# A change to a kernel

A Trainium2 kernel in raw Bass. Each change is traced through the code before it is run; then its result is given, and at the end why.

## The inputs

From the reference program:

~~~python
D_MODEL = 2048
BATCH = 1
SEQ = 256
DEPTH = 1
GRID_W = 64
CTX_LEN = 256
RWKV_HEADS = 16
RWKV_HEAD_DIM = 64
RWKV_WIDTH = RWKV_HEADS * RWKV_HEAD_DIM
DECAY_LORA = 96
ICL_LORA = 96
GATE_LORA = 64
RWKV_GN_EPS = 64e-5
GLA_HEADS = 4
GLA_KEY_DIM = 128
GLA_VAL_DIM = 256
GLA_QK_WIDTH = GLA_HEADS * GLA_KEY_DIM
GLA_V_WIDTH = GLA_HEADS * GLA_VAL_DIM
GLA_GATE_LORA = 16
GLA_TAU = 16.0
GLA_CHUNK = 64
GLA_NORM_EPS = 1e-5
D_FF_RAW = -(-8 * D_MODEL // 3)
D_FF = -(-D_FF_RAW // 256) * 256
NORM_EPS = 1e-6
RWKV_SPLITS = (RWKV_WIDTH, RWKV_WIDTH, RWKV_WIDTH, DECAY_LORA, DECAY_LORA, ICL_LORA, ICL_LORA, GATE_LORA)
GLA_SPLITS = (GLA_QK_WIDTH, GLA_QK_WIDTH, GLA_V_WIDTH, GLA_V_WIDTH, GLA_GATE_LORA, GLA_GATE_LORA)
RWKV_IN = sum(RWKV_SPLITS)
MIX_IN = RWKV_IN + sum(GLA_SPLITS)
N_IN = MIX_IN + 2 * D_MODEL
kernel_name = 'hybrid_rwkv7_gla_gated_dit_block'
~~~

The reference program's inputs, by name, type and shape:

~~~text
x: float32 [1, 256, 2048]
c: float32 [1, 2048]
ctx: float32 [1, 256, 2048]
c_ctx: float32 [2048]
ada_w: float32 [1, 2048, 12288]
ada_b: float32 [1, 12288]
norm_pre_mix: float32 [1, 2048]
norm_post_mix: float32 [1, 2048]
norm_pre_ffn: float32 [1, 2048]
norm_post_ffn: float32 [1, 2048]
w_in: float32 [1, 2048, 10720]
shift_mu: float32 [1, 3520]
rwkv_w0: float32 [1, 2, 1024]
rwkv_w2: float32 [1, 2, 96, 1024]
rwkv_a0: float32 [1, 2, 1024]
rwkv_a2: float32 [1, 2, 96, 1024]
rwkv_g2: float32 [1, 64, 1024]
rwkv_k_k: float32 [1, 1024]
rwkv_k_a: float32 [1, 1024]
rwkv_r_k: float32 [1, 16, 64]
rwkv_ln_g: float32 [1, 1024]
rwkv_ln_b: float32 [1, 1024]
w_rwkv_up: float32 [1, 1024, 2048]
gla_alpha_up: float32 [1, 2, 16, 512]
gla_alpha_b: float32 [1, 2, 512]
gla_norm_g: float32 [1, 1024]
w_gla_up: float32 [1, 1024, 2048]
w_out: float32 [1, 2048, 2048]
ffn_w_gate: float32 [1, 2048, 5632]
ffn_w_up: float32 [1, 2048, 5632]
ffn_w_down: float32 [1, 5632, 2048]
~~~

## The kernel

This version passes the check below. Parts that the changes do not touch are left out, as marked.

~~~python
import math
from contextlib import ExitStack
import concourse.bass as bass
from concourse import mybir
D = 2048
SEQ = 256
CTX = 256
GRID_W = 64
GRID_H = SEQ // GRID_W
RH, RD = 16, 64
RW = RH * RD
LORA = 96
GLORA = 64
GH, GK, GV = 4, 128, 256
GQW, GVW = GH * GK, GH * GV
GLR = 16
FF = 5632
P = 128
KT = D // P
TOK = CTX + SEQ
RWKV_IN = 3 * RW + 4 * LORA + GLORA
MIX_IN = RWKV_IN + 2 * GQW + 2 * GVW + 2 * GLR
PAIRS = RW // P
C = 64
NCH = TOK // C
# ... lines 26 to 63 left out
def hybrid_block(nc, A, out):
# ... lines 65 to 87 left out
    shared_d = dram("rwkv_kk_v_scratch", (P, 2 * PAIRS, TOK))
    r_d = dram("rwkv_r_scratch", (P, PAIRS, SEQ))
    dir_d = dram("rwkv_dir_scratch", (2, P, 3 * PAIRS, TOK))
# ... lines 91 to 226 left out
def phase_inputs(nc, A, env):
# ... lines 228 to 248 left out
        q, at = COL[name], 0
# ... lines 250 to 282 left out
    with ExitStack() as st:
        prow = alloc(st, "prow", [P, PROWS, P])
        xt = alloc(st, "xt", [P, 2, D])
# ... lines 286 to 494 left out
def phase_w_in(nc, A, env):
# ... lines 496 to 506 left out
    with ExitStack() as st:
# ... lines 508 to 532 left out
        with nc.Block() as block:
# ... lines 534 to 580 left out
            def _(pool):
# ... lines 582 to 589 left out
                pool.tensor_tensor(hx[:, KH:], b32(h_hi)[:, KH:, CTX:], b32(h_lo)[:, KH:, CTX:], ALU.add).then_inc(s_hx, 1)
            @block.vector
            def _(dve):
                def copy(seg, i, before, g, back=0):
# ... lines 594 to 598 left out
                    if seg[2]:
# ... lines 600 to 603 left out
                        dve.tensor_tensor(stage[:, g, :, CTX:], both[:, :, 0:SEQ], low[:], ALU.add).then_inc(s_evac, 1)
# ... lines 605 to 631 left out
                for n, wide in enumerate(LORA_WIDE):
# ... lines 633 to 635 left out
                    if n == LATE_FOLDS // 2:
                        dve.wait_ge(s_fold, LATE_FOLDS)
                        dve.tensor_tensor(hx[:, 0:KH], b32(h_hi)[:, 0:KH, CTX:], b32(h_lo)[:, 0:KH, CTX:], ALU.add)\
# ... lines 639 to 725 left out
class Gates:
# ... lines 727 to 736 left out
        self.first, self.tiles, self.banks = first, tiles, banks
# ... lines 738 to 747 left out
        at = MIX_IN + P * (self.first + t)
# ... lines 749 to 762 left out
    def copy(self, act, t):
# ... lines 764 to 767 left out
        act.activation(self.stage[:, s], self.banks[t % len(self.banks)][:, 0:SEQ], ACT.Copy).then_inc(self.copied, 1)
    def store(self, eng, t):
        eng.wait_ge(self.copied, t + 1)
        eng.dma_start(self.px[T_GATE + self.first + t, :, CTX:], self.stage[:, t % self.STAGES])\
# ... lines 772 to 775 left out
def phase_rwkv_pre(nc, A, out, env):
    alloc, psum, sem, col, px = (env[k] for k in ("alloc", "psum", "sem", "col", "px"))
    shared_d, r_d, dir_d, post_d = (env[k] for k in ("shared_d", "r_d", "dir_d", "post_d"))
# ... lines 779 to 795 left out
    s_lw, s_u, s_nak, s_kd, s_ks = (sem(f"r_{n}") for n in
# ... lines 797 to 802 left out
    with ExitStack() as st:
# ... lines 804 to 816 left out
        kmix = alloc(st, "kmix", [P, 2, TOK])
# ... lines 818 to 820 left out
        sh = alloc(st, "sh", [P, 3, 2, TOK])
        rr = alloc(st, "rr", [P, 3, SEQ])
        sg = alloc(st, "sg", [P, 2, 2, 2, TOK])
        dr = alloc(st, "dr", [P, 2, 2, 3, TOK])
        u = alloc(st, "u", [P, 2, 2, TOK])
        ks = alloc(st, "ks", [P, 2, SEQ])
# ... lines 827 to 833 left out
        lead, per = 32, (KT * gates.tiles - 32) // PAIRS
        def finished(j):
            return [t for t in range(gates.tiles) if lead + per * j < KT * (t + 1) <= lead + per * (j + 1)]
        with nc.Block() as block:
            @block.sync
            def _(sp):
# ... lines 840 to 845 left out
                def load(j):
# ... lines 847 to 852 left out
                          .then_inc(s_in[j % 2], 16)
                    sp.dma_start(rpad[:, j % 2, 1:SEQ + 1], px[T_R + j, :, CTX:]).then_inc(s_in[j % 2], 16)
                def store(j):
# ... lines 856 to 862 stand in the diff
                    sp.wait_ge(s_kd, 2 * (j + 1))
                    sp.wait_ge(s_lw, 2 * (j + 1))
                    for d in range(2):
                        sp.dma_start(dir_d[d].rearrange("p (a j) t -> p a j t", a=3)[:, :, j, :], dr[:, b, d])\
# ... lines 867 to 875 left out
                for j in range(PAIRS):
                    if j + 2 < PAIRS:
# ... lines 878 to 883 left out
                for b in range(2):
                    sp.wait_ge(s_st[b], 16 * N_ST * PAIRS // 2)
                for n in range(3):
                    sp.wait_ge(s_sh[n], 32 * ((PAIRS + 2 - n) // 3))
            @block.gpsimd
            def _(pool):
# ... lines 890 to 905 left out
                for j in range(PAIRS):
# ... lines 907 to 909 left out
                    for d in range(2):
                        pool.wait_ge(s_sg, 4 * j + 2 * d + 1)
                        pool.tensor_scalar(dr[:, b, d, 0, :], sg[:, b, 0, d, :], -DECAY_TOP, None, ALU.mult)\
                            .then_inc(s_lw, 1)
                        pool.wait_ge(s_sg, 4 * j + 2 * d + 2)
                        if j >= 2:
                            pool.wait_ge(s_kd, 2 * (j - 1))
                        pool.tensor_scalar(u[:, b, d, :], sg[:, b, 1, d, :], col("rwkv_k_a", j), one_minus_ka[:, j:j + 1],
                                           ALU.mult, ALU.add).then_inc(s_u, 1)
                    if j + 2 < PAIRS:
                        neighbours(j + 2)
            @block.scalar
            def _(act):
                act.wait_ge(s_lx, 80)
                for n in range(5):
                    act.activation(lmid[:, n], lpad[:, n, :, 1:SEQ + 1], ACT.Copy,
# ... lines 926 to 931 left out
                def middle(j):
# ... lines 933 to 936 left out
                    for n, m in enumerate((PAIRS + j, 2 * PAIRS + j)):
                        act.activation(mid[:, b, n], pad[:, b, n, :, 1:SEQ + 1], ACT.Copy,
                                       scale=one_minus_mu[:, m:m + 1])
                    act.activation(rmid[:, b, :], rpad[:, b, 1:SEQ + 1], ACT.Copy, scale=one_minus_mu[:, j:j + 1])\
                       .then_inc(s_mk, 1)
                def gate(j):
# ... lines 943 to 945 left out
                    act.activation(post[:, j % 2, 1, :], pgate, ACT.Copy).then_inc(s_post, 1)
                middle(0)
                middle(1)
                for j in range(PAIRS):
# ... lines 950 to 960 left out
                    for d in range(2):
                        for w, name in enumerate(("rwkv_w0", "rwkv_a0")):
                            act.wait_ge(s_z, 4 * j + 2 * d + w + 1)
                            act.activation(sg[:, b, w, d, :], pz[2 * w + d][:], ACT.Sigmoid,
                                           bias=col(name, d * PAIRS + j)).then_inc(s_sg, 1)
# ... lines 966 to 969 left out
                    if j + 2 < PAIRS:
                        middle(j + 2)
                gate(PAIRS - 1)
            @block.tensor
            def _(pe):
# ... lines 975 to 977 left out
                for j in range(PAIRS):
# ... lines 979 to 995 left out
                    pe.matmul(pbonus[:, 0:SEQ], head_ones[:], ks[:, b, :], start=True, stop=True)
                    pe.matmul(pgate[:, 0:SEQ], g2[:, at], lx[0:GLORA, 4, CTX:], start=True, stop=True).then_inc(s_bp, 1)
            @block.vector
            def _(dve):
# ... lines 1000 to 1011 left out
                def mix(j):
# ... lines 1013 to 1018 left out
                    for n, (o, m) in enumerate(((kmix[:, b, :], PAIRS + j), (sh[:, b3, 1, :], 2 * PAIRS + j))):
# ... lines 1020 to 1027 left out
                    dve.tensor_scalar(kx[:, b, :], kmix[:, b, :], col("rwkv_k_k", j), None, ALU.mult).then_inc(s_kx, 1)
                mix(0)
                for j in range(PAIRS):
                    b, b3 = j % 2, j % 3
                    if j + 1 < PAIRS:
                        mix(j + 1)
                    dve.wait_ge(s_ss, j + 1)
                    dve.tensor_scalar(nrm[:, b, :], pss[:], 1e-24, None, ALU.max).then_inc(s_mx, 1)
                    if j >= 2:
# ... lines 1037 to 1048 stand in the diff
                    dve.wait_ge(s_nrm, j + 1)
                    dve.reciprocal(nrm[:, b, :], nrm[:, b, :]).then_inc(s_inv, 1)
                    dve.wait_ge(s_inv, j + 1)
# ... lines 1052 to 1058 stand in the diff
def phase_rwkv_scan(nc, A, out, env, y_sum, yb, raw):
    alloc, psum, sem = (env[k] for k in ("alloc", "psum", "sem"))
    shared_d, r_d, dir_d, yb_d = (env[k] for k in ("shared_d", "r_d", "dir_d", "yb_d"))
    U8 = PAIRS
    GROW = 5
    names = {}
    def sm(name, d):
        if (name, d) not in names:
            names[name, d] = sem(f"s_{name}_{'fb'[d]}")
        return names[name, d]
    with ExitStack() as st:
        masks = alloc(st, "masks", [P, 2, 3 + GROW, C])
        half_eye = alloc(st, "half_eye", [P, U8, C])
        g = alloc(st, "b_gla", [P, U8, SEQ])
        eye = env["ident"]
        def pair_of(name, shape, dt=f32):
# ... lines 1075 to 1081 stand in the diff
        q12 = pair_of("q12", [U8, 2, C])
        first = pair_of("first", [U8, C])
        grown = pair_of("grown", [U8, C])
        turned = pair_of("turned", [U8, C])
        step = pair_of("step", [U8, C])
        cross = pair_of("cross", [U8, C])
        xt = pair_of("xt", [U8, C])
        t2r2 = pair_of("t2r2", [U8, 2, C])
# ... lines 1090 to 1099 stand in the diff
        refs = alloc(st, "refs", [P, 2])
        pa = [psum(st, f"pa{d}", 2 * U8 * C) for d in range(2)]
        pb = [psum(st, f"pb{d}", 2 * U8 * C) for d in range(2)]
        BANK = 512
        gates = env["gates"].begin(st, env, "s", 2 * KT - Gates.SCAN, Gates.SCAN,
                                   [pb[1][:, n * BANK:(n + 1) * BANK] for n in range(2)])
        STRICT, INCL, LOWER, LEVEL = range(4)
        HEAD = [slice(0, C), slice(C, P)]
        def flat(t):
            return t[:].rearrange("p u c -> p (u c)")
        def quads(t):
            return t.rearrange("p (b u) c -> p b u c", b=2)
        def by_parity(t):
            return t.rearrange("p (u b) c -> p b u c", b=2)
        def over_units(t):
            return t.unsqueeze(1).unsqueeze(1).broadcast_to([P, 2, U8 // 2, C])
        def mask(n, d):
            return over_units(masks[:, d, n, :])
        def narrow(p, part=0):
            at = part * (BANK // 2)
            return p[:].rearrange("p (b x) -> p b x", b=2)[:, :, at:at + BANK // 2].rearrange("p b (u c) -> p b u c", c=C)
# ... lines 1121 to 1125 left out
        def by_feature(p, j, h, part=0):
            at = (j % 2) * BANK + part * (BANK // 2) + (j // 2) * C
            return p[HEAD[h], at:at + C]
# ... lines 1129 to 1137 stand in the diff
            return (pb if l % 2 else pa)[d]
        LAST = NCH - 1
        HALVES = [(c, d) for c in range(NCH) for d in range(2)]
        def latent(c):
            return c >= CTX // C
        def first_latent(c):
            return c == CTX // C
        def adds(c):
            return c >= NCH - 2
        def at_token(c, d):
            return (c - 4) * C if d == 0 else (LAST - c) * C
        def run(step):
            def go(name, at, *which):
                if at and name in step:
                    step[name](*at, *which)
            go("prepare", HALVES[0])
            go("forward", HALVES[0])
            for n in range(len(HALVES) + 2):
# ... lines 1156 to 1161 left out
                go("grow", lev, 0)
                go("stage", lev, 1)
                go("rhs", last)
                go("prepare1", now)
                go("grow", lev, 1)
                go("stage", lev, 2)
                go("u", last)
                go("from_state", last)
                go("prepare2", now)
                go("grow", lev, 2)
                go("stage", lev, 3)
                if early:
                    go("prepare", ahead)
                    go("forward", ahead)
                go("output", last)
# ... lines 1177 to 1183 stand in the diff
                go("scores2", now)
                go("grow", lev, 4)
                go("scores3", now)
                go("close", lev)
                go("ends", now)
                go("open", now)
                go("own_part", lev)
                go("tokens", now)
                go("flips", now)
                go("inverse", lev)
                go("flips2", now)
                if not early:
                    go("prepare", ahead)
                    go("forward", ahead)
                go("halve", lev)
        with nc.Block() as block:
            @block.sync
            def _(sp):
                for c, d in HALVES:
                    at = c * C if d == 0 else (LAST + 4 - c if latent(c) else LAST - 4 - c) * C
# ... lines 1204 to 1211 stand in the diff
                        sp.dma_start(masks[:], A["scan_masks"]).then_inc(sm("masks", 0), 16)
                    if c == 2 and d == 0:
                        sp.dma_start(g[:], yb_d).then_inc(sm("gla_in", 0), 16)
# ... lines 1215 to 1228 left out
            def _(dve):
# ... lines 1230 to 1234 left out
                for h in range(2):
                    own = eye[HEAD[h], HEAD[h]]
                    dve.tensor_scalar(half_eye[HEAD[h]], own.unsqueeze(1).broadcast_to([C, U8, C]), 0.5, None, ALU.mult).then_inc(sm("init", 0), 1)
                    for t in cross + first:
                        dve.tensor_copy(t[HEAD[h]], own.unsqueeze(1).broadcast_to([C, U8, C])).then_inc(sm("init", 0), 1)
# ... lines 1240 to 1244 left out
                def prepare(c, d):
                    rev = slice(None, None, -1 if d else 1)
                    dve.wait_ge(sm("in", d), c * 16 + 16)
# ... lines 1248 to 1259 stand in the diff
                    if c:
                        dve.wait_ge(sm("rhs", d), c)
                    dve.tensor_tensor(q12[d][:, :, 0, :], kkv[d][:, 0], decays(d, 1), ALU.mult).then_inc(sm("q1", d), 1)
# ... lines 1263 to 1269 left out
                def turn(c, d, l, src):
                    dve.transpose(turned[d][:], src).then_inc(sm("turned", d), 1)
                    dve.wait_ge(sm("turned", d), c * GROW + (l + 1))
                    dve.tensor_tensor(quads(step[d][:]), quads(turned[d][:]), mask(LEVEL + l, 1 - d), ALU.mult)\
                       .then_inc(sm("step", d), 1)
                def stage(c, d, l):
                    dve.wait_ge(sm("step", d), c * GROW + l)
                    dve.wait_ge(sm("level", d), c * GROW + l)
                    turn(c, d, l, narrow(level(d, l - 1)))
                def scores1(c, d):
# ... lines 1280 to 1284 left out
                    dve.copy_predicated(first[d][:], masks[:, 1 - d, LOWER, :].unsqueeze(1).broadcast_to([P, U8, C])
                                        .bitcast(mybir.dt.uint32), paired(pb[d])[:, :, 0, :])\
                       .then_inc(sm("first", d), 1)
                def scores2(c, d):
                    n = 2 if latent(c) else 1
                    dve.wait_ge(sm("t2r2", d), c + 1)
                    dve.tensor_tensor(t2r2[d][:, :, 0:n, :], paired(pa[d])[:, :, 0:n, :],
                                      masks[:, d, STRICT:STRICT + n, :].unsqueeze(1).broadcast_to([P, U8, n, C]), ALU.mult)\
                       .then_inc(sm("t2", d), 1)
                def scores3(c, d):
                    if latent(c):
                        dve.wait_ge(sm("n", d), c + 1)
                        dve.tensor_tensor(r1[d][:], paired(pb[d])[:, :, 1, :],
                                          masks[:, d, INCL, :].unsqueeze(1).broadcast_to([P, U8, C]), ALU.mult)\
                           .then_inc(sm("r1", d), 1)
# ... lines 1300 to 1313 left out
                def halve(c, d):
                    dve.wait_ge(sm("k", d), c + 1)
                    dve.scalar_tensor_tensor(out=quads(xt[d][:]), in0=narrow(pa[d]), scalar=0.5,
                                             in1=quads(half_eye[:]), op0=ALU.mult, op1=ALU.add)\
                       .then_inc(sm("inverse", d), 1)
                def state(c, d):
                    if c == LAST:
                        return
                    dve.wait_ge(sm("st", d), c + 1)
                    dve.tensor_tensor(by_parity(S[d][:]), by_parity(S[d][:]), narrow(pa[d], 1), ALU.add).then_inc(sm("sadd", d), 1)
                    dve.wait_ge(sm("sadd", d), c + 1)
                    dve.wait_ge(sm("e_end", d), c + 1)
                    dve.tensor_tensor(S[d][:], S[d][:], e_end[d][:].unsqueeze(2).broadcast_to([P, U8, C]), ALU.mult)\
                       .then_inc(sm("S", d), 1)
                def output(c, d):
# ... lines 1329 to 1333 left out
                    dve.tensor_tensor(by_parity(yat), by_parity(yat), narrow(pb[d]), ALU.add).then_inc(sm("ysum", d), 1)
                run(dict(prepare=prepare, prepare1=prepare1, prepare2=prepare2, prepare3=prepare3, stage=stage, scores1=scores1, scores2=scores2, scores3=scores3,
                         close=close, open=open_, halve=halve, state=state, output=output))
            @block.scalar
            def _(act):
                act.wait_ge(sm("init", 0), 16)
                def prepare(c, d):
                    act.wait_ge(sm("b", d), c + 1)
                    if c:
                        act.wait_ge(sm("s12", d), c)
                    act.activation(es[d][:], b[d][:], ACT.Exp, bias=refs[:, 1:2], scale=-1.0).then_inc(sm("es", d), 1)
# ... lines 1345 to 1351 left out
                def ends(c, d):
# ... lines 1353 to 1355 left out
                    act.activation(e_end[d][:].unsqueeze(2), b[d][:, :, last:last + 1], ACT.Exp).then_inc(sm("e_end", d), 1)
                    if (c, d) == (0, 0):
                        gates.copy(act, 0)
                def output(c, d):
                    if not latent(c) or adds(c):
                        return
                    act.wait_ge(sm("y", d), c - 3)
                    yat = y_sum[:, :, at_token(c, d):at_token(c, d) + C]
# ... lines 1364 to 1376 stand in the diff
                    if (c, d, l) == (0, 0, 4):
                        gates.copy(act, 1)
                def close(c, d):
                    act.wait_ge(sm("level", d), c * GROW + GROW)
                    act.activation(quads(grown[d][:]), narrow(level(d, GROW - 1)), ACT.Copy).then_inc(sm("grown", d), 1)
                def rhs_copy(c, d):
                    act.wait_ge(sm("rhs", d), c + 1)
# ... lines 1384 to 1390 stand in the diff
            def _(pool):
                for t in S:
                    pool.memset(t[:], 0.0).then_inc(sm("cleared", 0), 1)
# ... lines 1394 to 1399 left out
            def _(pe):
# ... lines 1401 to 1403 left out
                FOURS = [[(j, 0), (j + 1, 1), (j, 1), (j + 1, 0)] for j in range(0, U8, 2)]
                UNITS = [unit for four in FOURS for unit in four]
                def feat(t, j, h):
                    return t[HEAD[h], j, :]
                def tok(t, j, h):
# ... lines 1409 to 1414 stand in the diff
                    return tok if l % 2 else odd_last
                def scores1(c, d):
                    if (c, d) == (0, 1):
                        pe.wait_ge(gates.copied, Gates.SCAN)
                    pe.wait_ge(sm("q1", d), c + 1)
                    pe.wait_ge(sm("s12", d), c + 1)
# ... lines 1421 to 1425 left out
                        else:
                            pe.wait_ge(sm("ycopy", d), c - 4)
                    n = 2 if latent(c) else 1
# ... lines 1429 to 1435 stand in the diff
                    n = 2 if latent(c) else 1
# ... lines 1437 to 1449 stand in the diff
                    pe.wait_ge(sm("first", d), c + 1)
                    if latent(c):
                        pe.wait_ge(sm("r1", d), c - 3)
# ... lines 1453 to 1462 stand in the diff
                    pe.wait_ge(sm("step", d), c * GROW + (l + 1))
                    if l:
                        pe.wait_ge(sm("grown", d), c * GROW + l)
                    if l == 0:
                        pe.wait_ge(sm("s1t", d), c + 1)
                    if l == 1:
                        pe.wait_ge(sm("s2t", d), c + 1)
                    src, of = (grown, held(l - 1)) if l else (first, tok)
                    for j, h in UNITS:
# ... lines 1472 to 1474 left out
                def inverse(c, d):
# ... lines 1476 to 1478 left out
                    for j, h in UNITS:
                        last = pe.matmul(placed(GROW)(pa[d], j, h), of(cross[d], j, h), of(grown[d], j, h),
                                         start=True, stop=True)
# ... lines 1482 to 1490 stand in the diff
                        pe.wait_ge(sm("S", d), c)
                    pe.wait_ge(sm("own", d), c + 1)
                    for j, h in UNITS:
                        last = pe.matmul(by_token(pb[d], j, h), feat(q12[d][:, :, 0, :], j, h), feat(S[d], j, h), start=False, stop=True, skip_group_check=True)
                    last.then_inc(sm("rhs", d), 1)
                def u_step(c, d):
# ... lines 1497 to 1503 stand in the diff
                        return
                    pe.wait_ge(sm("rhsc", d), c + 1)
                    for j, h in UNITS:
                        last = pe.matmul(by_feature(pb[d], j, h), feat(S[d], j, h), feat(q12[d][:, :, 1, :], j, h), start=j < 2, stop=False, skip_group_check=True)
                    last.then_inc(sm("from_state", d), 1)
                def output(c, d):
                    if not latent(c):
                        return
                    pe.wait_ge(sm("r1", d), c - 3)
# ... lines 1513 to 1548 stand in the diff
    ident, ones, yb_d = (env[k] for k in ("ident", "ones", "yb_d"))
    BT = SEQ // P
    LEVELS = 8
# ... lines 1552 to 1568 left out
    with ExitStack() as st:
# ... lines 1570 to 1579 left out
        vt = alloc(st, "g_vt", [P, 2 * BT, GVW])
# ... lines 1581 to 1584 left out
        kc = alloc(st, "kc", [P, GH, CTX])
        kct = alloc(st, "kct", [P, GH, BT, P])
        S = [alloc(st, f"g_S{d}", [P, GH, GV]) for d in range(2)]
# ... lines 1588 to 1593 left out
        one = alloc(st, "one", [P, 1])
# ... lines 1595 to 1601 left out
        with nc.Block() as block:
            @block.sync
            def _(sp):
# ... lines 1605 to 1614 left out
                sp.dma_start(qr[:], rows(T_GQ, GH, CTX)).then_inc(s_q, 16)
                sp.dma_start(gm[:], A["gla_masks"]).then_inc(s_mask, 16)
                sp.dma_start(gr[:], rows(T_GG, VT, CTX)).then_inc(s_g, 16)
# ... lines 1618 to 1632 left out
            def _(pool):
                pool.wait_ge(s_k, 16)
                pool.tensor_copy(k[:].rearrange("p f (c r) -> p f c r", r=GRID_H), colmajor(kr[:, :, CTX:])).then_inc(s_kp, 1)
                pool.wait_ge(s_v, 16)
                pool.tensor_copy(vp[:].rearrange("p f (c r) -> p f c r", r=GRID_H), colmajor(vr[:, :, CTX:])).then_inc(s_vp, 1)
# ... lines 1638 to 1643 left out
            def _(act):
                for n in range(2 * GH):
# ... lines 1646 to 1648 left out
                    act.activation(zb[d][:, h, 0:CTX], pl[n % 4][:, 0:CTX], ACT.Identity, bias=bias)
                    act.activation(zb[d][:, h, CTX:].rearrange("p (c r) -> p c r", r=GRID_H),
                                   pl[n % 4][:, CTX:].rearrange("p (r c) -> p c r", c=GRID_W), ACT.Identity,
# ... lines 1652 to 1665 left out
                for f in range(GH):
                    act.activation(q[:, f].rearrange("p (c r) -> p c r", r=GRID_H),
                                   qr[:, f].rearrange("p (r c) -> p c r", c=GRID_W), ACT.Copy, scale=float(GK) ** -0.5)
                    act.activation(q_twice[:, f].rearrange("p (c r) -> p c r", r=GRID_H),
                                   qr[:, f].rearrange("p (r c) -> p c r", c=GRID_W), ACT.Copy,
                                   scale=2 * float(GK) ** -0.5).then_inc(s_qp, 1)
                for n in range(2 * VT * BT // 4):
                    act.wait_ge(s_vt, n + 1)
                    blk, f = n // 2, 4 * (n % 2)
                    act.activation(vt[:, blk, f * P:(f + 4) * P], pl[n % 4][:], ACT.Copy).then_inc(s_vtc, 1)
                for d in range(2):
                    act.wait_ge(s_be, d + 1)
                    act.activation(kc[:], kc[:], ACT.Exp, scale=1 / GLA_TAU).then_inc(s_bx, 1)
                    act.activation(qb[d][:], B[d][:, :, CTX:], ACT.Exp, scale=1 / GLA_TAU).then_inc(s_qb, 1)
                    for n in range(2):
                        act.wait_ge(s_kt, 2 * d + n + 1)
                        act.activation(kct[:, 2 * n:2 * n + 2].rearrange("p f b s -> p (f b s)"), pl[n][:], ACT.Copy)\
                           .then_inc(s_ktc, 1)
                    for n in range(2):
                        act.wait_ge(s_S, 2 * d + n + 1)
                        act.activation(S[d][:, 2 * n:2 * n + 2, :].rearrange("p f v -> p (f v)"), pl[2 + n][:], ACT.Copy)\
# ... lines 1687 to 1689 left out
                for n, (l, d) in enumerate(ORDER):
# ... lines 1691 to 1695 left out
                    if l == LEVELS - 1:
                        act.wait_ge(s_att, n + 1)
                        src, dst = (0, 1) if d == 0 else (1, 0)
                        act.activation(att[:, :, src, dst, :], pl[2 * (n % 2)][:].rearrange("p (h t) -> p h t", h=GH),
                                       ACT.Copy).then_inc(s_sel2, 1)
                gates.copy(act, 12)
                gates.copy(act, 13)
                for n in range(VT // 2):
                    act.wait_ge(s_o, n + 1)
                    act.activation(o[:, 2 * n:2 * n + 2, :], po[n][:].rearrange("p (f t) -> p f t", f=2), ACT.Copy)\
# ... lines 1706 to 1715 left out
            def _(dve):
# ... lines 1717 to 1722 left out
                dve.tensor_reduce(fold[:], ident[:].rearrange("p (b j) -> p j b", j=32).unsqueeze(1)
                                  .broadcast_to([P, 4, 32, 4]), mybir.AxisListType.X, ALU.add).then_inc(s_fold, 1)
# ... lines 1725 to 1732 left out
                for d in range(2):
# ... lines 1734 to 1739 left out
                    rev = slice(None, None, -1 if d else 1)
                    dve.tensor_tensor_scan(out=B[d][:].rearrange("p h t -> p (h t)")[:, rev],
                                           data0=keep[:].rearrange("p h t -> p (h t)"),
                                           data1=zb[d][:].rearrange("p h t -> p (h t)")[:, rev], initial=0.0,
                                           op0=ALU.mult, op1=ALU.add).then_inc(s_b, 1)
                for d in range(2):
                    end = 0 if d else CTX - 1
# ... lines 1747 to 1749 left out
                    dve.tensor_tensor(kc[:], B[d][:, :, end:end + 1].broadcast_to([P, GH, CTX]), B[d][:, :, 0:CTX],
# ... lines 1751 to 1753 left out
                    dve.tensor_tensor(kc[:], kc[:], kr[:, :, 0:CTX], ALU.mult).then_inc(s_kc, 1)
# ... lines 1755 to 1757 left out
                def diff(n):
# ... lines 1759 to 1763 left out
                    x = B[d][:, :, CTX:].rearrange("p h (n two m) -> p h n two m", two=2, m=m)
# ... lines 1765 to 1915 left out
def phase_mix(nc, A, out, env, y, ya, yb, m, h2, hid, slots, raw, place):
# ... lines 1917 to 1950 left out
    row = place("o_gain_row", 64, [P, D])
# ... lines 1952 to 1956 left out
    half = place("f_low", 126, [P, 2, 2, SEQ])
# ... lines 1958 to 1977 left out
    with ExitStack() as st:
# ... lines 1979 to 1994 left out
        with nc.Block() as block:
            @block.sync
            def _(sp):
# ... lines 1998 to 2015 left out
                for t in range(2 * NT, 2 * NT + KT):
# ... lines 2017 to 2020 left out
                    if k == 6:
# ... lines 2022 to 2024 left out
                        sp.dma_start(row[:], row_d[0:1, :].broadcast_to([P, D])).then_inc(s_row, 16)
# ... lines 2026 to 2034 left out
                for t in range(RAW, ND):
                    dring.load(sp, wd[:, t:t + 1, :], t, t, (1, TILE))
                    if t == RAW + 2:
                        sp.wait_ge(fring.used, T_UP)
                        sp.dma_start(drow[:], row_d[1:2, :].broadcast_to([P, D])).then_inc(s_drow, 16)
# ... lines 2040 to 2044 left out
            def _(act):
                def low_half(t):
# ... lines 2047 to 2049 left out
                    act.activation(low[:], two_banks(pp[t % 2], 1), ACT.Copy).then_inc(s_low, 1)
# ... lines 2051 to 2058 left out
                def ya_hi(c):
                    act.wait_ge(s_y, c + 1)
                    act.activation(two(ya[:, 0], c), two(y, c), ACT.Copy).then_inc(s_yahi, 1)
                def m_hi(n):
                    act.wait_ge(s_m, n + 1)
                    act.activation(m[:, 0, 2 * n:2 * n + 2, :], work[:, n % 2], ACT.Copy).then_inc(s_hi, 1)
# ... lines 2065 to 2127 left out
                for p in range(KT // 2):
                    act.wait_ge(s_hb, 2 * p + 2)
                    act.activation(h2[:, 0, 2 * p:2 * p + 2, :], hb[:, p % 2], ACT.Copy).then_inc(s_hhi, 1)
# ... lines 2131 to 2135 left out
                def hid_hi(n, at):
                    act.wait_ge(s_fb, n + 1)
                    act.activation(hid[:, 0, bass.ds(at, 2), :], stage[:], ACT.Copy).then_inc(s_fhi, 1)
# ... lines 2139 to 2177 left out
            def _(dve):
# ... lines 2179 to 2301 left out
                def sums(n, g):
# ... lines 2303 to 2306 left out
                    for b in range(2):
                        dve.tensor_copy(half[:, b], two_banks(pf[g][b], 1)).then_inc(s_flow, 1)
                    dve.wait_ge(s_flow, n * 2 + 1)
                    dve.tensor_tensor(stage[:], two_banks(pf[g][0], 0), half[:, 0], ALU.add).then_inc(s_gate, 1)
                    dve.wait_ge(s_flow, n * 2 + 2)
                    dve.tensor_tensor(up[:], two_banks(pf[g][1], 0), half[:, 1], ALU.add).then_inc(s_up, 1)
# ... lines 2313 to 2568 left out
~~~

## The check

Each version is built for the chip and then run in the instruction-level simulator with its race detector on. The run must end, and the outputs must be finite and agree with the reference within bounds. A version can fail by a data race, a semaphore race, a deadlock, NaN or inf, wrong values, a read of memory that it has not written, or a refusal by the build. The simulator fills memory that was never written with NaN and refuses most reads of bytes that still belong to an earlier tile.

## Change 1, to the kernel above

~~~diff
--- before.py
+++ after.py
@@ -856,7 +856,8 @@
                     b = j % 2
                     sp.wait_ge(s_kk, j + 1)
                     sp.wait_ge(s_mix, 3 * (j + 1))
-                    sp.dma_start(shared_d.rearrange("p (a j) t -> p a j t", a=2)[:, :, j, :], sh[:, j % 3])\
+                    beside = PAIRS + 1 - 2 * b
+                    sp.dma_start(shared_d[:, j:j + beside + 1:beside, :], sh[:, j % 3])\
                       .then_inc(s_sh[j % 3], 16)
                     sp.dma_start(r_d[:, j, :], rr[:, j % 3, :]).then_inc(s_sh[j % 3], 16)
                     sp.wait_ge(s_nak, 2 * (j + 1))
@@ -1037,12 +1038,12 @@
                         dve.wait_ge(s_st[b], 16 * N_ST * (j // 2))
                     for d in range(2):
                         dve.wait_ge(s_u, 2 * j + d + 1)
-                        dve.tensor_tensor(dr[:, b, d, 2, :], u[:, b, d, :], kmix[:, b, :], ALU.mult).then_inc(s_kd, 1)
+                        dve.tensor_tensor(dr[:, b, d, 2 - b, :], u[:, b, d, :], kmix[:, b, :], ALU.mult).then_inc(s_kd, 1)
                     dve.wait_ge(s_kd, 2 * (j + 1))
                     dve.wait_ge(s_mix, 3 * (j + 1))
                     if j >= 2:
                         dve.wait_ge(s_bp, j - 1)
-                    dve.tensor_tensor(ks[:, b, :], dr[:, b, 0, 2, CTX:], dr[:, b, 1, 2, CTX:], ALU.add).then_inc(s_ks, 1)
+                    dve.tensor_tensor(ks[:, b, :], dr[:, b, 0, 2 - b, CTX:], dr[:, b, 1, 2 - b, CTX:], ALU.add).then_inc(s_ks, 1)
                     dve.wait_ge(s_ks, j + 1)
                     dve.scalar_tensor_tensor(out=ks[:, b, :], in0=ks[:, b, :], scalar=col("rwkv_r_k", j),
                                              in1=rr[:, b3, :], op0=ALU.mult, op1=ALU.mult).then_inc(s_rk, 1)
@@ -1052,7 +1053,7 @@
                     dve.tensor_tensor(sh[:, b3, 0, :], kx[:, b, :], nrm[:, b, :], ALU.mult).then_inc(s_kk, 1)
                     dve.wait_ge(s_kk, j + 1)
                     for d in range(2):
-                        dve.scalar_tensor_tensor(out=dr[:, b, d, 1, :], in0=sg[:, b, 1, d, :], scalar=-1.0,
+                        dve.scalar_tensor_tensor(out=dr[:, b, d, 1 + b, :], in0=sg[:, b, 1, d, :], scalar=-1.0,
                                                  in1=sh[:, b3, 0, :], op0=ALU.mult, op1=ALU.mult).then_inc(s_nak, 1)
                     dve.wait_ge(s_bp, j + 1)
                     dve.tensor_tensor(post[:, b, 0, :], pbonus[:, 0:SEQ], sh[:, b3, 1, CTX:], ALU.mult).then_inc(s_post, 1)
@@ -1075,7 +1076,8 @@
             return [alloc(st, f"{name}_{x}", [P] + shape, dt) for x in "fb"]
         kkv = pair_of("kkv", [2, U8, C])
         rc = pair_of("rc", [U8, C])
-        ldr = pair_of("ldr", [3, U8, C])
+        ld = pair_of("ld", [U8, C])
+        s12 = pair_of("s12", [U8, 2, C])
         b = pair_of("b", [U8, C])
         e2 = pair_of("e2", [U8, C + 1])
         es = pair_of("es", [U8, C])
@@ -1090,10 +1092,8 @@
         t2, r2 = [[t[:, :, n, :] for t in t2r2] for n in range(2)]
         r1 = pair_of("r1", [U8, C])
         rhs = pair_of("rhs", [U8, C])
-        vt = pair_of("vt", [U8, C])
-        s1t = pair_of("s1t", [U8, C])
-        s2t = pair_of("s2t", [U8, C])
-        u = pair_of("u", [U8, C])
+        uv = pair_of("uv", [2, U8, C])
+        s12t = pair_of("s12t", [2 * U8, C])
         S = pair_of("S", [U8, C])
         e_end = pair_of("e_end", [U8])
         keep = alloc(st, "keep", [P, U8 * C])
@@ -1129,9 +1129,12 @@
         def by_token(p, j, h, part=0):
             at = h * BANK + part * (BANK // 2) + (j // 2) * C
             return p[HEAD[j % 2], at:at + C]
-        def by_token_pair(p, j, h, n):
+        def by_token_pair(p, j, h, n, half):
             at = h * BANK + (j // 2) * 2 * C
-            return p[HEAD[j % 2], at:at + n * C]
+            return p[HEAD[half], at:at + n * C]
+        def in_flips(p, j, h):
+            at = (j // 4) * BANK + (j // 2 % 2) * P + h * C
+            return p[HEAD[j % 2], at:at + C]
         def placed(l):
             return by_token if l % 2 else by_feature
         def level(d, l):
@@ -1177,7 +1180,6 @@
                 go("output2", last)
                 go("prepare3", now)
                 go("state", last)
-                go("state2", last)
                 go("grow", lev, 3)
                 go("stage", lev, 4)
                 go("scores1", now)
@@ -1204,8 +1206,10 @@
                     if c:
                         for n in ("q1", "b", "s2tr"):
                             sp.wait_ge(sm(n, d), c)
-                    sp.dma_start(ldr[d][:].rearrange("p a u t -> p (a u) t"), dir_d[d, :, :, at:at + C])\
-                      .then_inc(sm("in", d), 16)
+                    sp.dma_start(ld[d][:], dir_d[d, :, 0:U8, at:at + C]).then_inc(sm("in", d), 16)
+                    for x in range(2):
+                        sp.dma_start(s12[d][:, :, x, :], dir_d[d, :, U8 * (x + 1):U8 * (x + 2), at:at + C])\
+                          .then_inc(sm("in_s", d), 16)
                     sp.dma_start(kkv[d][:].rearrange("p a u t -> p (a u) t"), shared_d[:, :, at:at + C])\
                       .then_inc(sm("in_kkv", d), 16)
                     if c == 0 and d == 0:
@@ -1248,12 +1252,13 @@
                     if c:
                         dve.wait_ge(sm("e_end", d), c)
                     dve.tensor_tensor_scan(out=flat(b[d])[:, rev], data0=keep[:],
-                                           data1=ldr[d][:, 0].rearrange("p u c -> p (u c)")[:, rev], initial=0.0,
+                                           data1=flat(ld[d])[:, rev], initial=0.0,
                                            op0=ALU.mult, op1=ALU.add).then_inc(sm("b", d), 1)
                 def prepare1(c, d):
                     dve.wait_ge(sm("es", d), c + 1)
-                    dve.tensor_tensor(ldr[d][:, 1:3], ldr[d][:, 1:3], es[d][:].unsqueeze(1).broadcast_to([P, 2, U8, C]),
-                                      ALU.mult).then_inc(sm("s12", d), 1)
+                    dve.wait_ge(sm("in_s", d), c * 32 + 32)
+                    dve.tensor_tensor(s12[d][:], s12[d][:], es[d][:].unsqueeze(2).broadcast_to([P, U8, 2, C]), ALU.mult)\
+                       .then_inc(sm("s12", d), 1)
                 def prepare2(c, d):
                     dve.wait_ge(sm("in_kkv", d), c * 16 + 16)
                     dve.wait_ge(sm("e2", d), c + 1)
@@ -1364,13 +1369,14 @@
                     act.activation(by_parity(yat), narrow(pb[d]), ACT.Copy).then_inc(sm("ycopy", d), 1)
                 def tokens(c, d):
                     act.wait_ge(sm("vtr", d), c + 1)
-                    act.activation(quads(vt[d][:]), narrow(pb[d]), ACT.Copy).then_inc(sm("vt", d), 1)
+                    for x in range(2):
+                        act.activation(quads(uv[d][HEAD[x], 1 - x]), narrow(pb[d])[HEAD[x]], ACT.Copy).then_inc(sm("vt", d), 1)
                 def flips(c, d):
                     act.wait_ge(sm("s1tr", d), c + 1)
-                    act.activation(quads(s1t[d][:]), narrow(pa[d]), ACT.Copy).then_inc(sm("s1t", d), 1)
+                    act.activation(quads(s12t[d][:, 0:U8]), narrow(pa[d]), ACT.Copy).then_inc(sm("s1t", d), 1)
                 def flips2(c, d):
                     act.wait_ge(sm("s2tr", d), c + 1)
-                    act.activation(quads(s2t[d][:]), narrow(pb[d]), ACT.Copy).then_inc(sm("s2t", d), 1)
+                    act.activation(quads(s12t[d][:, U8:]), narrow(pb[d]), ACT.Copy).then_inc(sm("s2t", d), 1)
                 def stage(c, d, l):
                     act.wait_ge(sm("turned", d), c * GROW + (l + 1))
                     act.activation(quads(grown[d][:]), narrow(level(d, l - 1)), ACT.Copy).then_inc(sm("grown", d), 1)
@@ -1384,7 +1390,8 @@
                     act.activation(quads(rhs[d][:]), narrow(pb[d]), ACT.Copy).then_inc(sm("rhsc", d), 1)
                 def u_step(c, d):
                     act.wait_ge(sm("u", d), c + 1)
-                    act.activation(quads(u[d][:]), narrow(pa[d]), ACT.Copy).then_inc(sm("uc", d), 1)
+                    for x in range(2):
+                        act.activation(quads(uv[d][HEAD[x], x]), narrow(pa[d])[HEAD[x]], ACT.Copy).then_inc(sm("uc", d), 1)
                 run(dict(prepare=prepare, forward=forward, ends=ends, output=output,
                          tokens=tokens, flips=flips, flips2=flips2, stage=stage, close=close, rhs=rhs_copy, u=u_step))
             @block.gpsimd
@@ -1409,6 +1416,16 @@
                     return t[HEAD[j % 2], U8 // 2 * h + j // 2, :]
                 def flip(t, j, h):
                     return t[HEAD[j % 2], j // 2 * 2 + h, :]
+                def v_of(d, j, h):
+                    return uv[d][HEAD[1 - j % 2], j % 2, j // 2 * 2 + h, :]
+                def u_of(d, j, h):
+                    return uv[d][HEAD[j % 2], j % 2, j // 2 * 2 + h, :]
+                def across(t, j, h):
+                    return t[HEAD[1 - j % 2], U8 // 2 * h + j // 2, :]
+                def s1_of(d, j, h):
+                    return s12[d][HEAD[h], j, j % 2, :]
+                def s2_of(d, j, h):
+                    return s12[d][HEAD[h], j, 1 - j % 2, :]
                 def odd_last(t, j, h):
                     return t[HEAD[h], U8 // 2 * (j % 2) + j // 2, :]
                 def held(l):
@@ -1429,7 +1446,7 @@
                     if latent(c):
                         pe.wait_ge(sm("q2", d), c - 3)
                     for j, h in UNITS:
-                        last = pe.matmul(by_token_pair(pb[d], j, h, n), feat(ldr[d][:, 1], j, h),
+                        last = pe.matmul(by_token_pair(pb[d], j, h, n, j % 2), s1_of(d, j, h),
                                          q12[d][HEAD[h], j, 0:n, :].rearrange("p q c -> p (q c)"), start=True, stop=True)
                     last.then_inc(sm("n", d), 1)
                 def scores2(c, d):
@@ -1437,13 +1454,18 @@
                     if c:
                         pe.wait_ge(sm("sadd", d), c)
                     for j, h in UNITS:
-                        last = pe.matmul(by_token_pair(pa[d], j, h, n), feat(ldr[d][:, 2], j, h),
+                        last = pe.matmul(by_token_pair(pa[d], j, h, n, 1 - j % 2), s2_of(d, j, h),
                                          q12[d][HEAD[h], j, 0:n, :].rearrange("p q c -> p (q c)"), start=True, stop=True)
                     last.then_inc(sm("t2r2", d), 1)
                 def turn_all(p, t, d):
                     for j in range(0, U8, 2):
                         at = (j // 4) * BANK + (j // 2 % 2) * P
                         last = pe.transpose(p[d][:, at:at + P], t[:, j:j + 2, :].rearrange("p u c -> p (u c)"), eye[:])
+                    return last
+                def turn_factors(p, pairs, d):
+                    for j in pairs:
+                        at = (j // 2 % 2) * BANK + (j % 2) * P
+                        last = pe.transpose(p[d][:, at:at + P], s12[d][:, j].rearrange("p x c -> p (x c)"), eye[:])
                     return last
                 def tokens(c, d):
                     pe.wait_ge(sm("in_kkv", d), c * 16 + 16)
@@ -1453,10 +1475,10 @@
                     turn_all(pb, kkv[d][:, 1], d).then_inc(sm("vtr", d), 1)
                 def flips(c, d):
                     pe.wait_ge(sm("t2", d), c + 1)
-                    turn_all(pa, ldr[d][:, 1], d).then_inc(sm("s1tr", d), 1)
+                    turn_factors(pa, range(U8 // 2), d).then_inc(sm("s1tr", d), 1)
                 def flips2(c, d):
-                    pe.wait_ge(sm("vt", d), c + 1)
-                    turn_all(pb, ldr[d][:, 2], d).then_inc(sm("s2tr", d), 1)
+                    pe.wait_ge(sm("vt", d), c * 2 + 2)
+                    turn_factors(pb, range(U8 // 2, U8), d).then_inc(sm("s2tr", d), 1)
                 def grow(c, d, l):
                     if (c, d) == (0, 0) and l < 4:
                         gates.multiply(pe, KT + 4 * l, 4)
@@ -1482,9 +1504,9 @@
                     last.then_inc(sm("k", d), 1)
                 def own_part(c, d):
                     pe.wait_ge(sm("t2", d), c + 1)
-                    pe.wait_ge(sm("vt", d), c + 1)
+                    pe.wait_ge(sm("vt", d), c * 2 + 2)
                     for j, h in UNITS:
-                        last = pe.matmul(by_token(pb[d], j, h), tok(t2[d], j, h), flip(vt[d], j, h), start=j < 2, stop=False, skip_group_check=True)
+                        last = pe.matmul(by_token(pb[d], j, h), across(t2[d], j, h), v_of(d, j, h), start=j < 2, stop=False, skip_group_check=True)
                     last.then_inc(sm("own", d), 1)
                 def rhs_sum(c, d):
                     if c:
@@ -1497,7 +1519,7 @@
                     pe.wait_ge(sm("inverse", d), c + 1)
                     pe.wait_ge(sm("rhsc", d), c + 1)
                     for j, h in UNITS:
-                        last = pe.matmul(by_token(pa[d], j, h), tok(xt[d], j, h), tok(rhs[d], j, h), start=True, stop=True)
+                        last = pe.matmul(in_flips(pa[d], j, h), tok(xt[d], j, h), tok(rhs[d], j, h), start=True, stop=True)
                     last.then_inc(sm("u", d), 1)
                 def from_state(c, d):
                     if not latent(c):
@@ -1513,36 +1535,28 @@
                     pe.wait_ge(sm("t2", d), c + 1)
                     pe.wait_ge(sm("from_state", d), c - 3)
                     for j, h in UNITS:
-                        pe.matmul(by_feature(pb[d], j, h), flip(vt[d], j, h), tok(r2[d], j, h), start=False, stop=False, skip_group_check=True)
+                        pe.matmul(by_feature(pb[d], j, h), v_of(d, j, h), across(r2[d], j, h), start=False, stop=False, skip_group_check=True)
                 def output2(c, d):
                     if not latent(c):
                         return
-                    pe.wait_ge(sm("uc", d), c + 1)
+                    pe.wait_ge(sm("uc", d), c * 2 + 2)
                     for j, h in UNITS:
-                        last = pe.matmul(by_feature(pb[d], j, h), tok(u[d], j, h), tok(r1[d], j, h), start=False, stop=True, skip_group_check=True)
+                        last = pe.matmul(by_feature(pb[d], j, h), u_of(d, j, h), tok(r1[d], j, h), start=False, stop=True, skip_group_check=True)
                     last.then_inc(sm("y", d), 1)
                 def state(c, d):
                     if c == LAST:
                         return
-                    pe.wait_ge(sm("uc", d), c + 1)
+                    pe.wait_ge(sm("uc", d), c * 2 + 2)
+                    pe.wait_ge(sm("s1t", d), c + 1)
                     pe.wait_ge(sm("s2t", d), c + 1)
-                    for j, h in UNITS:
-                        last = pe.matmul(by_feature(pa[d], j, h, 1), flip(s2t[d], j, h), flip(vt[d], j, h), start=j < 2,
-                                         stop=False, skip_group_check=True)
-                    last.then_inc(sm("st_own", d), 1)
-                def state2(c, d):
-                    if c == LAST:
-                        return
-                    pe.wait_ge(sm("uc", d), c + 1)
-                    pe.wait_ge(sm("s1t", d), c + 1)
-                    pe.wait_ge(sm("st_own", d), c + 1)
-                    for j, h in UNITS:
-                        last = pe.matmul(by_feature(pa[d], j, h, 1), flip(s1t[d], j, h), tok(u[d], j, h), start=False, stop=True,
-                                         skip_group_check=True)
+                    for j in range(U8):
+                        for h in range(2):
+                            last = pe.matmul(by_feature(pa[d], j, h, 1), s12t[d][:, 2 * j + h, :], uv[d][:, j % 2, j // 2 * 2 + h, :],
+                                             start=True, stop=True)
                     last.then_inc(sm("st", d), 1)
                 run(dict(scores1=scores1, scores2=scores2, tokens=tokens, flips=flips, flips2=flips2,
                          grow=grow, inverse=inverse, own_part=own_part, rhs=rhs_sum, u=u_step,
-                         from_state=from_state, state=state, state2=state2, output=output, output2=output2))
+                         from_state=from_state, state=state, output=output, output2=output2))
 GLA_COPY = {4: 6, 8: 8, 13: 10}
 def phase_gla(nc, A, out, env):
     alloc, psum, sem, col, px = (env[k] for k in ("alloc", "psum", "sem", "col", "px"))
~~~

### Trace

1. The hunks in order.
 - Pre phase, sync: the `shared_d` rows for `sh[:, j % 3]` become `j` and `j + beside`.
 - Pre phase, vector: k·u goes to `dr` index `2 - b`, nak to `1 + b`, and `ks` reads `2 - b`.
 - Scan tiles: `ldr` becomes `ld` and `s12`; `vt`/`u` become `uv`; `s1t`/`s2t` become `s12t`.
 - Helpers: `by_token_pair` gains `half`; `in_flips` is new; `state2` leaves the schedule.
 - Sync loads: one DMA on `in`, two on the new `in_s`.
 - Vector: the scan reads `ld`, and `prepare1` scales `s12`.
 - Scalar: two copies each for `vt` and `uc`; `s12t` halves.
 - PE: new operand helpers, `turn_factors`, `across`/`v_of`/`u_of`, and one K=128 matmul per unit in `state`.

2. Rows of `shared_d`. j=0: beside 9, rows 0 and 9. j=1: beside 7, rows 1 and 8. j=6: `6:16:9` gives 6, 15. j=7: `7:15:7` gives 7, 14. Every row of 16 is written once; kk is in place and v is swapped within each pair of slots. Closed, provided the v reader undoes the swap (step 5).

3. Does `dr` keep its meaning? Even j: nak at 1, kd at 2. Odd j: kd at 1, nak at 2. The `ks` sum reads kd for both. Index 0 stays with GpSimd, and the `s_st[b]` wait still precedes the writes. In the scan `s12[:, u, x]` comes from rows `8(x+1)+u`, so `s1_of` index `j % 2` is nak and `s2_of` index `1 - j % 2` is kd. Right for j=0, 3, 7.

4. Loads. `in_s` rises by 32 per chunk, and `prepare1` waits `c * 32 + 32`, both DMAs in full. The next pair is issued after `q1 >= c`; q1 follows `prepare1` on VectorE, so increments of two chunks do not mix. The last reader of `s12` is `flips2`, covered by `s2tr`; `ld` is covered by `b`. Sizes: 3 units become 1+2 and 4 become 2+2, so space is unchanged. Two semaphores come with `in_s`, and two leave with `st_own`.

5. v path. `turn_all` on `kkv[:, 1]` puts slot j on partitions 0-63 and slot j+1 on 64-127; with the swap, the low half is the odd pair's v. The copy for x=0 writes `uv[HEAD[0], 1]`, and for x=1 `uv[HEAD[1], 0]`. `v_of` for j odd reads HEAD[0], index 1; for j even HEAD[1], index 0. The column index is `j//2*2 + h` on both sides. Closed. Waits on `vt` become `c * 2 + 2`, equal to two increments per chunk.

6. u path. `in_flips` for j=5, h=1 is bank 1, column 64, HEAD[1]; `narrow` reads it as unit 5 = `j//2*2 + h`. The copy goes to `uv[HEAD[1], 1]`, and `u_of` reads that. Two row tiles write one bank, but j even lands on partitions 0-63 and j odd on 64-127, different quadrants. Closed.

7. Factors. `turn_factors` for j=3: bank 1, column 128, so `narrow` units 6 and 7 = `2 * j + h`. For j=7 the place is the same, and the copy into `s12t[:, U8:]` gives 14 and 15. The partition half is x. In `state` at even j, the low half is nak with u and the high half kd with v; at odd j, low is kd with v and high nak with u. One K=128 matmul gives the old two-term sum. `start=True` on each clears bits only, and nothing accumulates afterwards. The waits on `uc`, `s1t`, `s2t` precede it. Part 1 of `pa` is then read by VectorE after `st`. Closed.

8. `s12t` and `uv` rewrite. For the same d, `state` of the last chunk is issued before `tokens` and `flips` of the present one; the copies wait for those later PE instructions, and PE matmuls complete in program order. Closed.

9. Scores. `scores2` writes `HEAD[1 - j % 2]` in bank h with operands on HEAD[h]: each bank sees one row tile. The `t2r2` product keeps partitions, and `across` reads that half. `across(t2)` and `v_of` share partitions, so the contraction is aligned. The mask must serve both parities already, since each half held causal units of its own.

10. Row tiles of the accumulations. `own_part` moves from row tile `j % 2` to `1 - j % 2`; `rhs_sum` uses row tile h in the same bank and quadrants, but waits `own >= c + 1`. Closed by that wait. `output` likewise moves: `v_of` and `across(r2)` sit on `HEAD[1 - j % 2]`, with output `by_feature(pb, j, h)`, bank `j % 2`. Against `from_state` (row tile h), `pe.wait_ge(sm("from_state", d), c - 3)` closes it.

11. Is `output2` ordered behind `output`? For j=0, h=0 of latent chunk c=4, `output` writes pb bank 0, partitions 0-63, columns 0-63, from partitions 64-127: row tile 1. `output2` adds to the same place from `u_of`, partitions 0-63: row tile 0. Before the change both read `HEAD[j % 2]`, one row tile. Now every even j is row tile 1 then 0 in bank 0, and every odd j row tile 0 then 1 in bank 1.

12. Which wait stands between them? `output` has no `then_inc`. The schedule issues `go("output", last)` and next `go("output2", last)`. `output2` waits only `uc >= 2c + 2` (10 for c=4), which follows the `u` matmuls, issued before `from_state` and `output`. It can be satisfied already and says nothing of `output`. The tail of `output` is (6,0), (7,1), (6,1), (7,0): (6,0) writes bank 0, partitions 0-63 from row tile 1, three instructions ahead of the (0,0) of `output2` from row tile 0 into that bank and quadrant.

13. Does queue order suffice? The Trainium skill's PSUM page says different row tiles may not access one bank at the same time, that software must synchronise them, and that two such writes to one bank × quadrant raise the collision error. The TensorE page has matmuls on different tiles running concurrently, with starts about 4 ns apart. Program-order completion does not prevent that overlap. The suspicion stands.

14. Weighing. Layout, counts, start flags and space agree. The one fault is the unsynchronised `output` to `output2` pair on `pb[d]`, present in every latent chunk for both directions. The values would be right if the two ran serially, so the forecast is a PSUM bank conflict reported as a data race. The doubt is whether the detector treats in-order PE writes as ordered across row tiles.

Verdict before the run: it fails with a data race (chance of passing: 24 in 100).

### Result

The version failed with a data race.

~~~text
PsumBankConflict: PSUM bank conflict (core 0): PE WRITE(pb0) and the earlier PE WRITE(pb0) both use PSUM bank 4, partitions 0-31, and nothing orders them: the earlier instruction is PE instruction #5172 and engine PE is only synchronized with PE instructions through #5143. PSUM collision: two Tensor Engine matmuls from different row tiles (stationary operands at SBUF partitions 64 and 0, tiling mode 64x64) write the same PSUM bank quadrant (partitions 0-63 and 0-63) without ordering. The PE array runs different row tiles of one tiling mode concurrently; on trn2 this is NRT error 1004 (PSUM_COLLISION) at 4 or more fp32 columns per matmul and silently wrong sums at 1-2 columns.
Prior Instruction I-9791 :  PE Matmult out=[dt.float32@pb0_set+192:[[1024, 64], [1, 64]]] in=[dt.float32@t2r2_f_set+65984:[[1024, 64], [1, 64]], dt.float32@uv_f_set+65920:[[1024, 64], [1, 64]]] start_tensor_calc=False stop_tensor_calc=False tile_size=(64, 64) tile_position=(64, 0) 
Current Instruction I-9796 :  PE Matmult wait:S[s_uc_f]>=10 out=[dt.float32@pb0_set:[[1024, 64], [1, 64]]] in=[dt.float32@r1_f_set:[[512, 64], [1, 64]], dt.float32@uv_f_set:[[1024, 64], [1, 64]]] start_tensor_calc=False stop_tensor_calc=True tile_size=(64, 64) tile_position=(0, 0) 
~~~

## Trying a fix

Steps 11 to 13 found this: I-9791 is `output`'s (6,0), t2r2 offset 65984 = 64 * 1024 + 448, out column 192; I-9796 is `output2`'s (0,0), holding only `s_uc_f` >= 10. `output2` needs a completion count from `output`'s last matmul.

~~~diff
--- before.py
+++ after.py
@@ -1536,9 +1536,11 @@
                     pe.wait_ge(sm("from_state", d), c - 3)
                     for j, h in UNITS:
-                        pe.matmul(by_feature(pb[d], j, h), v_of(d, j, h), across(r2[d], j, h), start=False, stop=False, skip_group_check=True)
+                        last = pe.matmul(by_feature(pb[d], j, h), v_of(d, j, h), across(r2[d], j, h), start=False, stop=False, skip_group_check=True)
+                    last.then_inc(sm("yv", 0), 1)
                 def output2(c, d):
                     if not latent(c):
                         return
                     pe.wait_ge(sm("uc", d), c * 2 + 2)
+                    pe.wait_ge(sm("yv", 0), 2 * (c - CTX // C) + d + 1)
                     for j, h in UNITS:
                         last = pe.matmul(by_feature(pb[d], j, h), u_of(d, j, h), tok(r1[d], j, h), start=False, stop=True, skip_group_check=True)
~~~

Matmuls complete in program order, so the count from `output`'s last one covers all sixteen. `HALVES` alternates directions and latent chunks start at 4, giving waits 1 to 8, each met by the `output` just issued. One semaphore serves both directions; a full semaphore budget is a small risk. The other changed PSUM writes have waits between row tiles. Wrong values in the unreached later chunks remain possible, but the layout arithmetic agrees. Chance of passing: 86 in 100.

The patched version passed the check.

The pass confirms that `output2`'s wait on `yv` supplies the missing order and that the counts 1 to 8 are met in the simulator; the patched version was not run on a chip. The patch cures the fault. It gives up only the overlap of `output`'s last matmuls with the first of `output2`, and keeps the whole change. No second fault showed in the later chunks. The try's "The other changed PSUM writes have waits between row tiles" is too broad: inside `u_step` and inside `own_part` two row tiles write one bank with no wait between them, and these are safe because even j writes partitions 0-63 and odd j partitions 64-127, which are different quadrants.

## Why change 1 failed

The deciding rule is in the Trainium skill's PSUM page and in the message: different row tiles of one tiling mode may not write one bank × quadrant at once, and queue order does not prevent it.

In the first kernel `flip(vt[d], j, h)` and `tok(u[d], j, h)` both sat on `HEAD[j % 2]`, so one row tile per bank protected the two loops.

On a chip this is error 1004 from 4 fp32 columns per matmul, and these write 64 (not run).

The trace in hindsight. The forecast of a failure was right, and by the true cause. Steps 11 to 13 decided it.

One count in step 12 is false: "three instructions ahead of the (0,0)". After (6,0) come (7,1), (6,1) and (7,0), so (0,0) is the fourth matmul later, with three between.

Step 9's "The mask must serve both parities already" is an inference from the first kernel, which passed with the same mask over even units on one half and odd units on the other; the masks' contents are not printed. Step 8's order of `last` against `now` rests on left-out schedule lines.

The result settles step 14's doubt: the checker does not treat in-order PE writes as ordered across row tiles. The patched version's pass supports the layout and counts of steps 2 to 9 in the simulator.

To carry over. When a change moves matmul operands to other SBUF partitions, compare the row tiles of all matmuls that write one PSUM bank × quadrant, inside a loop as well as between loops. Where they now differ and the tiling mode is the same, look for a wait, direct or through another engine, or an explicit drain, that shows the earlier write complete before the later one starts.
